# A change to a kernel

A Trainium2 kernel in Tile. Each change is traced through the code before it is run; then its result is given, and at the end why.

## The inputs

From the reference program:

~~~python
D_MODEL = 1024
BATCH = 1
SEQ = 512
DEPTH = 2
GRID_W = 64
CTX_LEN = 256
N_MIXERS = 2
NA_HEADS = 16
NA_HEAD_DIM = D_MODEL // NA_HEADS
NA_KH_MAX = 8
NA_KW = 16
NA_KB = 2 * NA_KW
NA_NCB = GRID_W // NA_KW
SG_CHUNK = 128
SG_HALF = 3 * D_MODEL
SG_GROUP_CH = 128
SG_GROUPS = SG_HALF // SG_GROUP_CH
MLP_HIDDEN = 4 * D_MODEL
N_ATTN_LAYERS = (DEPTH + N_MIXERS - 1) // N_MIXERS
N_SG_LAYERS = DEPTH // N_MIXERS
EPS = 1e-6
NEG_INF = -1e30
kernel_name = "hybrid_natten_gmlp_dit_prefix"
_drawn_inputs = setup_inputs
def setup_inputs(seed: int = 0) -> dict:
    key = jax.random.key(seed)
    ks = jax.random.split(key, 24)
    f32 = jnp.float32
    nrm = lambda k, shape, s: jax.random.normal(k, shape, f32) * s
    D = D_MODEL
    return {
        "x": nrm(ks[0], (BATCH, SEQ, D), 1.0),
        "c": nrm(ks[1], (BATCH, D), 1.0),
        "ctx": nrm(ks[2], (BATCH, CTX_LEN, D), 1.0),
        "c_ctx": nrm(ks[3], (D,), 1.0),
        "ada_w": nrm(ks[4], (DEPTH, D, 6 * D), 0.5 * D ** -0.5),
        "ada_b": nrm(ks[5], (DEPTH, 6 * D), 0.02),
        "norm1_g": 1.0 + nrm(ks[6], (DEPTH, D), 0.02),
        "norm2_g": 1.0 + nrm(ks[7], (DEPTH, D), 0.02),
        "mlp_w1": nrm(ks[8], (DEPTH, D, MLP_HIDDEN), D ** -0.5),
        "mlp_w2": nrm(ks[9], (DEPTH, MLP_HIDDEN, D), MLP_HIDDEN ** -0.5),
        "na_w_qkv": nrm(ks[10], (N_ATTN_LAYERS, D, 3 * D), D ** -0.5),
        "na_q_norm": 1.0 + nrm(ks[11], (N_ATTN_LAYERS, NA_HEAD_DIM), 0.02),
        "na_k_norm": 1.0 + nrm(ks[12], (N_ATTN_LAYERS, NA_HEAD_DIM), 0.02),
        "na_rpb": nrm(ks[13], (N_ATTN_LAYERS, NA_HEADS, 2 * NA_KH_MAX - 1, 2 * NA_KW - 1), 0.02),
        "na_w_o": nrm(ks[14], (N_ATTN_LAYERS, D, D), D ** -0.5),
        "sg_w_in": nrm(ks[15], (N_SG_LAYERS, D, 2 * SG_HALF), D ** -0.5),
        "sg_b_in": nrm(ks[16], (N_SG_LAYERS, 2 * SG_HALF), 0.02),
        "sg_ln_g": 1.0 + nrm(ks[17], (N_SG_LAYERS, SG_HALF), 0.02),
        "sg_ln_b": nrm(ks[18], (N_SG_LAYERS, SG_HALF), 0.02),
        "sg_w_s": nrm(ks[19], (N_SG_LAYERS, SG_GROUPS, SG_CHUNK, SG_CHUNK), SG_CHUNK ** -0.5),
        "sg_b_s": 1.0 + nrm(ks[20], (N_SG_LAYERS, SG_GROUPS, SG_CHUNK), 0.02),
        "sg_w_o": nrm(ks[21], (N_SG_LAYERS, SG_HALF, D), SG_HALF ** -0.5),
    }
def setup_inputs(seed=0):
    import zlib
    import numpy as np
    out = dict(_drawn_inputs(seed))
    spreads = {}
    factors = {'norm1_g': 8.0,
     'norm2_g': 4.423,
     'na_q_norm': 8.0,
     'na_k_norm': 8.0,
     'na_rpb': 26.619,
     'sg_b_in': 8.0,
     'sg_ln_g': 32.915,
     'sg_ln_b': 35.32,
     'sg_b_s': 34.1}
    for name, (base, spread) in spreads.items():
        noise = np.random.default_rng([zlib.crc32(name.encode()), seed]).standard_normal(out[name].shape)
        drawn = base * np.exp(spread * noise) if base else spread * noise
        out[name] = __import__('jax').numpy.asarray(drawn.astype(out[name].dtype))
    for name, factor in factors.items():
        out[name] = (out[name] * factor).astype(out[name].dtype)
    return out
~~~

## The kernel

This version passes the check below.

~~~python
from contextlib import ExitStack
import numpy as np
import concourse.bass as bass
import concourse.tile as tile
from concourse import mybir
from concourse.masks import make_identity
from concourse._compat import with_exitstack
F32 = mybir.dt.float32
F32R = mybir.dt.float32r
AF = mybir.ActivationFunctionType
ALU = mybir.AluOpType
AX = mybir.AxisListType
PSUM = bass.MemoryType.PSUM
P = 128
D = 1024
KC = D // P
T = 512
TC = 256
NPAIR = 8
HID = 4096
SGH = 3072
NG = 24
EPS = 1e-6
UNIT = 1536
KOFF = (0, 1, 3, 4)
COL_N1 = (0, 16)
COL_N2 = (8, 24)
COL_ADAB = 32
COL_BINU = 128
COL_CC = 152
NCOLS = 168
SECTIONS = [("qkv", NPAIR * KC, 384), ("o", KC * NPAIR, P),
            ("1a0", 128, P), ("2a0", 128, P), ("1a1", 128, P), ("2a1", 128, P),
            ("v", 6 * KC, 512),
            ("u0", 48, P), ("s0", 48, P), ("u1", 48, P), ("s1", 48, P),
            ("u2", 48, P), ("s2", 48, P), ("u3", 48, P), ("s3", 48, P),
            ("1b0", 128, P), ("2b0", 128, P), ("1b1", 128, P), ("2b1", 128, P)]
COLUMNS = sum(n * w for _, n, w in SECTIONS)
class Weights:
    def __init__(self, nc, raw_pool, pool, wall, ahead=2):
        self.nc, self.raw_pool, self.pool, self.ahead, self.wall = nc, raw_pool, pool, ahead, wall
        self.first, self.width = {}, {}
        c = 0
        for key, n, w in SECTIONS:
            self.first[key], self.width[key] = c, w
            c += n * w
        self.tiles = {}
        self.raw = {}
        self.loaded = self.done = 0
        self.more, self.parts = None, 4
    def load(self, unit, note=lambda i: None):
        while self.loaded <= min(unit, self.wall.shape[0] - 1):
            raw = self.raw_pool.tile([P, UNIT], F32, tag="raw", bufs=2, name="raw")
            note(self.nc.sync.dma_start(out=raw, in_=self.wall[self.loaded]))
            self.raw[self.loaded] = raw
            self.loaded += 1
    def casts(self, act, vec):
        self.load(self.done)
        raw = self.raw.pop(self.done)
        pool = self.more if self.more is not None and self.done % 4 == 3 else self.pool
        hi = pool.tile([P, UNIT], F32R, tag="whi", name="whi")
        lo = pool.tile([P, UNIT], F32R, tag="wlo", name="wlo")
        self.tiles[self.done] = (hi, lo)
        self.done += 1
        def part(c):
            cs = slice(c, c + UNIT // self.parts)
            act.copy(out=hi[:, cs], in_=raw[:, cs])
            vec.tensor_tensor(out=lo[:, cs], in0=raw[:, cs], in1=hi[:, cs], op=ALU.subtract)
        return [lambda c=c: part(c) for c in range(0, UNIT, UNIT // self.parts)]
    def upto(self, unit):
        while self.done <= min(unit, self.wall.shape[0] - 1):
            for part in self.casts(self.nc.scalar, self.nc.vector):
                part()
    def get(self, key, i):
        w = self.width[key]
        u, c = divmod(self.first[key] + i * w, UNIT)
        assert c + w <= UNIT
        self.upto(u + self.ahead - 1)
        hi, lo = self.tiles[u]
        return hi[:, c:c + w], lo[:, c:c + w]
@with_exitstack
def backbone_kernel(ctx: ExitStack, tc: tile.TileContext, x0T, xT, cols, ada0, ada1, qknorm, bias_t,
                    wall, wsT, bs, binv, lngb, out):
    nc = tc.nc
    vec, act, pe, pool = nc.vector, nc.scalar, nc.tensor, nc.gpsimd
    const = ctx.enter_context(tc.tile_pool(name="const", bufs=1))
    raw_pool = ctx.enter_context(tc.tile_pool(name="rawp", bufs=2))
    hp = ctx.enter_context(tc.tile_pool(name="hp", bufs=1))
    ps = ctx.enter_context(tc.tile_pool(name="ps", bufs=1, space=PSUM))
    def bank(tag, bufs):
        return ps.tile([P, 512], F32, tag=tag, bufs=bufs, name="ps_" + tag)
    def mm():
        return bank("mm", 3)
    W = Weights(nc, raw_pool, ctx.enter_context(tc.tile_pool(name="wa", bufs=3)), wall)
    ident = const.tile([P, P], F32, name="ident")
    make_identity(nc, ident)
    ones = const.tile([P, P], F32, name="ones")
    vec.memset(ones, 1.0)
    eps = const.tile([P, 1], F32, name="eps")
    vec.memset(eps, EPS)
    col = const.tile([P, NCOLS], F32, name="col")
    mod = const.tile([P, 96], F32, name="mod")
    modc = const.tile([P, 16], F32, name="modc")
    A1 = [const.tile([P, KC], F32, name=f"A1_{l}") for l in range(2)]
    A2 = [const.tile([P, KC], F32, name=f"A2_{l}") for l in range(2)]
    A1c = const.tile([P, KC], F32, name="A1c")
    def mcol(l, v, kc):
        i = (l * 6 + v) * KC + kc
        return mod[:, i:i + 1]
    def mvec(l, v):
        i = (l * 6 + v) * KC
        return mod[:, i:i + KC]
    h_hi = [hp.tile([P, T], F32R, tag=f"hh{k}", name=f"hh{k}") for k in range(KC)]
    h_lo = [hp.tile([P, T], F32R, tag=f"hl{k}", name=f"hl{k}") for k in range(KC)]
    class Norm:
        def __init__(self, sp):
            self.sp = sp
            self.acc = sp.tile([P, T], F32, tag="acc", name="acc")
        def add(self, k, xk, c0, c1, eng):
            a = self.acc[:, c0:c1]
            if k == 0:
                act.activation(out=a, in_=xk[:, c0:c1], func=AF.Square)
            else:
                sq = self.sp.tile([P, c1 - c0], F32, tag=f"sq{c1 - c0}", name="sq")
                act.activation(out=sq, in_=xk[:, c0:c1], func=AF.Square)
                eng.tensor_tensor(out=a, in0=a, in1=sq, op=ALU.add)
        def finish(self, c0, c1):
            w = c1 - c0
            sps = bank("s", 2)
            pe.matmul(sps[:, :w], lhsT=ones, rhs=self.acc[:, c0:c1], start=True, stop=True)
            r = self.sp.tile([P, T], F32, tag="rstd", name="rstd")[:, c0:c1]
            act.activation(out=r, in_=sps[:, :w], func=AF.Sqrt, scale=1.0 / D, bias=eps)
            vec.reciprocal(out=r, in_=r)
            return r
    def modulated(sp, x, r, c0, c1, A, shift, hi, lo):
        for k in range(KC):
            t = sp.tile([P, T // 2], F32, tag="nt", bufs=3, name="nt")
            xk, hk, lk = x[k][:, c0:c1], hi[k][:, c0:c1], lo[k][:, c0:c1]
            if k % 3 == 1:
                pool.tensor_tensor(out=t, in0=xk, in1=r, op=ALU.mult)
                act.activation(out=t, in_=t, func=AF.Identity, scale=A[:, k:k + 1], bias=shift(k))
                act.copy(out=hk, in_=t)
                vec.tensor_tensor(out=lk, in0=t, in1=hk, op=ALU.subtract)
            else:
                vec.scalar_tensor_tensor(out=t, in0=xk, scalar=A[:, k:k + 1], in1=r, op0=ALU.mult, op1=ALU.mult)
                act.activation(out=hk, in_=t, func=AF.Identity, bias=shift(k))
                vec.scalar_tensor_tensor(out=lk, in0=t, scalar=shift(k), in1=hk, op0=ALU.add, op1=ALU.subtract)
    in_order = tc.keep_in_program_order
    class InOrder:
        def __init__(self, engine):
            self.engine = engine
        def __getattr__(self, name):
            f = getattr(self.engine, name)
            return lambda *a, **k: in_order(f(*a, **k))
    HALVES = ((0, T // 2), (T // 2, T))
    def products(o, terms, start, stop, shared=False, eng=pe):
        n = len(terms) * 3
        i = 0
        for (ah, al), (bh, bl) in terms:
            for a, b in ((ah, bh), (ah, bl), (al, bh)):
                eng.matmul(o, lhsT=a, rhs=b, start=start and i == 0, stop=stop and i == n - 1,
                           skip_group_check=shared)
                i += 1
    def qkv_products(o, t, w, k, begin=True, shared=False, eng=pe):
        if t < 4:
            s = slice(t * P, (t + 1) * P)
            products(o[:, :384], [((h_hi[k][:, s], h_lo[k][:, s]), w)], begin and k == 0, k == KC - 1,
                     eng=eng)
        else:
            s = slice((t - 4) * P, (t - 3) * P)
            products(o[:, :256], [((hc_hi[k][:, s], hc_lo[k][:, s]), (w[0][:, P:], w[1][:, P:]))],
                     begin and k == 0, k == KC - 1, shared, eng)
    act.dma_start(out=col, in_=cols)
    cb_pool = ExitStack()
    cbp = cb_pool.enter_context(tc.tile_pool(name="cbp", bufs=1, side="right"))
    cb = cbp.tile([P, D], F32, name="cb")
    gain = const.tile([P, 2, 64], F32, name="gain")
    kgain = const.tile([P, 64], F32, name="kgain")
    hc_stack = ExitStack()
    hcp = hc_stack.enter_context(tc.tile_pool(name="hcp", bufs=1))
    hc_hi = [hcp.tile([P, TC], F32R, name=f"hch{k}") for k in range(KC)]
    hc_lo = [hcp.tile([P, TC], F32R, name=f"hcl{k}") for k in range(KC)]
    def gains(o, scale, n0):
        vec.scalar_tensor_tensor(out=o, in0=scale, scalar=1.0, in1=col[:, n0:n0 + KC],
                                 op0=ALU.add, op1=ALU.mult)
    pre_stack = ExitStack()
    pre = pre_stack.enter_context(tc.tile_pool(name="pre", bufs=1))
    cc = pre.tile([P, KC, 32], F32, name="cc")
    vec.memset(cc, 0.0)
    act.activation(out=cc[:, :, :2], in_=col[:, COL_CC:COL_CC + 16].rearrange("p (k i) -> p k i", i=2), func=AF.Silu)
    o0 = [mm(), mm(), mm(), bank("o", 1)]
    oc = bank("t", 2)
    o0 += [oc[:, :256], oc[:, 256:]]
    with pre_stack:
        x0l = pre.tile([P, KC, T], F32, name="x0l")
        x0c = pre.tile([P, KC, TC], F32, name="x0c")
        rl = pre.tile([P, T], F32, name="rl")
        rc = pre.tile([P, TC], F32, name="rc")
        junk = pre.tile([P, 1], F32, name="junk")
        x0 = [x0l[:, :, :TC], x0l[:, :, TC:], x0c]
        pe_, vec_, act_ = InOrder(pe), InOrder(vec), InOrder(act)
        def squares(i):
            sq = pre.tile([P, KC, TC], F32, tag="psq", bufs=2, name="psq")
            for ks in (slice(0, KC // 2), slice(KC // 2, KC)):
                act_.activation(out=sq[:, ks], in_=x0[i][:, ks], func=AF.Square)
            return sq
        def fold(sq):
            h = KC // 2
            vec_.tensor_tensor(out=sq[:, :h], in0=sq[:, :h], in1=sq[:, h:], op=ALU.add)
        def total(sq, n):
            sps = bank("s", 2)
            for k in range(n):
                pe_.matmul(sps[:, :TC], lhsT=ones, rhs=sq[:, k], start=k == 0, stop=k == n - 1)
            return sps[:, :TC]
        def root(total, rr):
            act_.activation(out=rr, in_=total, func=AF.Sqrt, scale=1.0 / D, bias=eps)
            vec_.reciprocal(out=rr, in_=rr)
        def ada_load(g):
            aw = []
            for k in range(0, KC, 4):
                a = pre.tile([P, 4, 2, 256], F32, tag="aw", bufs=6, name="aw")
                for j in range(4):
                    src = ada0[k + j].rearrange("p (s c) -> p s c", s=2)[:, :, g * 256:(g + 1) * 256]
                    in_order(nc.sync.dma_start(out=a[:, j], in_=src))
                aw.append(a)
            return aw
        def ada_rows(g, aw):
            r = bank("s", 2)
            for k in range(KC):
                for n in range(4):
                    ns = slice(32 * n, 32 * n + 32)
                    pe_.matmul(r[ns, :P], lhsT=cc[:, k], rhs=aw[k // 4][:, k % 4, n // 2, (n % 2) * P:(n % 2 + 1) * P],
                              start=k == 0, stop=k == KC - 1, tile_position=(0, 32 * n))
            row = pre.tile([P, P], F32, tag="row", bufs=2, name="row")
            act_.copy(out=row, in_=r[:, :P])
            return row
        def ada_cols(g, row):
            tp = bank("t", 2)
            pe_.transpose(tp[:, :P], row, ident)
            tpv = tp[:, :P].rearrange("p (s c i) -> p s c i", s=2, c=2)
            def two(ap):
                return ap.rearrange("p (s c) -> p s c", s=2)[:, :, 2 * g:2 * g + 2]
            gs = slice(2 * g, 2 * g + 2)
            for m, A, i in ((mod[:, 0:16], A1[0], 0), (modc, A1c, 1)):
                vec_.tensor_tensor(out=two(m), in0=tpv[:, :, :, i], in1=two(col[:, COL_ADAB:COL_ADAB + 16]), op=ALU.add)
                vec_.scalar_tensor_tensor(out=A[:, gs], in0=m[:, KC + 2 * g:KC + 2 * g + 2], scalar=1.0,
                                         in1=col[:, COL_N1[0] + 2 * g:COL_N1[0] + 2 * g + 2],
                                         op0=ALU.add, op1=ALU.mult)
        lat = (x0l, rl, h_hi, h_lo, A1[0], mod)
        con = (x0c, rc, hc_hi, hc_lo, A1c, modc)
        def chunks(g, tokens, first=(), then=()):
            xs, rr, hi, lo, A, B = tokens
            ks = (2 * g, 2 * g + 1)
            ts = [pre.tile([P, T], F32, tag="h32", bufs=3, name="h32")[:, :rr.shape[-1]] for k in ks]
            for step in first:
                step()
            for k, t in zip(ks, ts):
                vec_.scalar_tensor_tensor(out=t, in0=xs[:, k], scalar=A[:, k:k + 1], in1=rr, op0=ALU.mult, op1=ALU.mult)
                act_.activation(out=hi[k], in_=t, func=AF.Identity, bias=B[:, k:k + 1])
            for k, t in zip(ks, ts):
                vec_.scalar_tensor_tensor(out=lo[k], in0=t, scalar=B[:, k:k + 1], in1=hi[k], op0=ALU.add, op1=ALU.subtract)
            for step in then:
                step()
        def lat_products(k, ts=range(4)):
            for t in ts:
                qkv_products(o0[t], t, W.get("qkv", k), k, eng=pe_)
        def con_products(g):
            for k in (2 * g, 2 * g + 1):
                for t in (4, 5):
                    qkv_products(o0[t], t, W.get("qkv", k), k, begin=t != 5, shared=True, eng=pe_)
        W.ahead = 1
        act_.activation(out=junk, in_=eps, func=AF.Sqrt)
        in_order(nc.sync.dma_start(out=x0[0], in_=x0T[0]))
        in_order(nc.sync.dma_start(out=x0[1], in_=x0T[1]))
        aw = [ada_load(0)]
        W.load(0, in_order)
        aw.append(ada_load(1))
        in_order(nc.sync.dma_start(out=x0[2], in_=x0T[2]))
        W.load(1, in_order)
        aw.append(ada_load(2))
        aw.append(ada_load(3))
        for n in range(2):
            o = bank("s", 2)
            for i in range(4):
                pe_.matmul(o[:, i * P:(i + 1) * P], lhsT=cc[:, 4 * n + i, 0:1].broadcast_to([P, P]), rhs=ident,
                           start=True, stop=True)
            act_.copy(out=cb[:, n * 512:(n + 1) * 512], in_=o)
        sa = squares(0)
        ta = total(sa, KC)
        sb = squares(1)
        fold(sb)
        tb = total(sb, KC // 2)
        root(ta, rl[:, :TC])
        root(tb, rl[:, TC:])
        row = ada_rows(0, aw[0])
        cast = W.casts(act_, vec_)
        cast[0]()
        ada_cols(0, row)
        chunks(0, lat, (), cast[1:])
        sc = squares(2)
        fold(sc)
        lat_products(0)
        row = ada_rows(1, aw[1])
        lat_products(1, range(2))
        ada_cols(1, row)
        lat_products(1, range(2, 4))
        chunks(1, lat)
        tc_ = total(sc, KC // 2)
        root(tc_, rc)
        cast = W.casts(act_, vec_)
        for step in cast:
            step()
        lat_products(2)
        chunks(0, con)
        row = ada_rows(2, aw[2])
        lat_products(3, range(2))
        ada_cols(2, row)
        lat_products(3, range(2, 4))
        chunks(1, con)
        con_products(0)
        chunks(2, lat)
        con_products(1)
        lat_products(4)
        row = ada_rows(3, aw[3])
        chunks(2, con)
        lat_products(5, range(2))
        ada_cols(3, row)
        lat_products(5, range(2, 4))
        con_products(2)
        chunks(3, lat)
        lat_products(6)
        for step in W.casts(act_, vec_):
            step()
        lat_products(7)
        chunks(3, con)
        con_products(3)
        for step in W.casts(act_, vec_):
            step()
        W.ahead = 2
        act.dma_start(out=gain[:, 0], in_=qknorm[0].partition_broadcast(P))
        act.dma_start(out=gain[:, 1], in_=qknorm[0].partition_broadcast(P))
        act.dma_start(out=kgain, in_=qknorm[1].partition_broadcast(P))
        vec.tensor_scalar(out=kgain, in0=kgain, scalar1=0.125, scalar2=None, op0=ALU.mult)
        vec.tensor_tensor(out=gain, in0=gain, in1=kgain.unsqueeze(1).broadcast_to([P, 2, 64]), op=ALU.mult)
    ap_stack = ExitStack()
    otp = ap_stack.enter_context(tc.tile_pool(name="otp", bufs=1, side="right", reuse_waits="tile"))
    OT = [otp.tile([P, T], F32, tag=f"ot{p}", name=f"ot{p}") for p in range(NPAIR - 1)]
    at_stack = ExitStack()
    aq = at_stack.enter_context(tc.tile_pool(name="aq", bufs=1, reuse_waits="tile"))
    at = at_stack.enter_context(tc.tile_pool(name="at", bufs=1, reuse_waits="tile"))
    def ada_block(i):
        idx = 16 + i
        a = cbp.tile([P, D], F32, tag="adaraw", name="adaraw")
        nc.sync.dma_start(out=a, in_=ada1[i])
        vec.tensor_tensor_reduce(out=a, in0=a, in1=cb, scale=1.0, scalar=0.0, op0=ALU.mult, op1=ALU.add,
                                 accum_out=mod[:, idx:idx + 1])
        if idx % KC == KC - 1:
            s = idx - KC + 1
            vec.tensor_tensor(out=mod[:, s:s + KC], in0=mod[:, s:s + KC],
                              in1=col[:, COL_ADAB + s:COL_ADAB + s + KC], op=ALU.add)
            l, v = divmod(idx // KC, 6)
            if v == 1:
                gains(A1[l], mvec(l, 1), COL_N1[l])
            if v == 4:
                gains(A2[l], mvec(l, 4), COL_N2[l])
    NPB = 8
    NV = [3, 3, 3, 3, 3, 3]
    vv = [[at.tile([P, 256], F32R, name=f"vv{b}_{t}") for b in range(NV[t])] for t in range(6)]
    pbuf = [at.tile([P, 640], F32, name=f"pb{i}") for i in range(NPB)]
    for b in pbuf:
        pool.memset(b.rearrange("p (s k) -> p s k", s=2)[:, :, :64], 0.0)
    bt = at.tile([P, 5, 256], F32, name="bt")
    pool.memset(bt[:, 4], 0.0)
    pairs = {}
    pe_ = InOrder(pe)
    RAW_BUFS = (2, 1, 2)
    def evict(p, t, o):
        st = pairs.setdefault(p, {"raw": {}})
        if "ss" not in st:
            st["ss"] = aq.tile([P, 20], F32, tag="ss", bufs=2, name="ss")
        n, s0 = (256, t * 4) if t < 4 else (128, 16 + (t - 4) * 2)
        i = t // 2
        if i not in st["raw"]:
            st["raw"][i] = aq.tile([P, 2, n], F32, tag=f"raw{i}", bufs=RAW_BUFS[i], name=f"raw{i}")
        sq = aq.tile([P, 256], F32, tag="sqa", bufs=2, name="sqa")
        act.activation(out=sq[:, :n], in_=o[:, :n], func=AF.Square)
        act.copy(out=st["raw"][i][:, t % 2], in_=o[:, :n])
        ov = o[:, n:n + 128].rearrange("p (h d) -> p h d", h=2)
        vx = vv[t][p % NV[t]].rearrange("p (x d) -> p x d", d=64)
        vhv, vlv = vx[:, 0:4:3], vx[:, 1:3]
        act.copy(out=vhv, in_=ov)
        vec.tensor_tensor(out=vlv, in0=ov, in1=vhv, op=ALU.subtract)
        last = vec.reduce_sum(st["ss"][:, s0:s0 + n // 64], sq[:, :n].rearrange("p (h d) -> p h d", d=64),
                              axis=AX.X)
        if p > 0 and t < 4 and 4 * (p - 1) + t < 24:
            with tc.issue_after(last.ins):
                ada_block(4 * (p - 1) + t)
    def a_steps(p, ts):
        open_ = {}
        def step(t, k):
            if k == 0:
                open_[t] = mm()
            qkv_products(open_[t], t, W.get("qkv", p * KC + k), k, eng=pe_)
            if k == KC - 1:
                evict(p, t, open_[t])
        return [lambda t=t, k=k: step(t, k) for t in ts for k in range(KC)]
    def f_steps(p):
        def norm():
            st = pairs[p]
            ss, raw = st["ss"], st["raw"]
            act.activation(out=ss, in_=ss, func=AF.Sqrt, scale=1.0 / 64, bias=eps)
            vec.reciprocal(out=ss, in_=ss)
            for i, n in ((2, 4), (0, 8), (1, 8)):
                rv = raw[i].rearrange("p t (h d) -> p (t h) d", d=64)
                vec.tensor_tensor(out=rv, in0=rv, in1=ss[:, 8 * i:8 * i + n].unsqueeze(2).broadcast_to([P, n, 64]),
                                  op=ALU.mult)
            for r in (raw[0], raw[1]):
                pool.tensor_tensor(out=r[:, :, :P], in0=r[:, :, :P],
                                   in1=gain.rearrange("p h d -> p (h d)").unsqueeze(1).broadcast_to([P, 2, P]),
                                   op=ALU.mult)
        def split(srcs):
            tb = bank("t", 2)
            n = len(srcs) * P
            for i, s in enumerate(srcs):
                pe_.transpose(tb[:, i * P:(i + 1) * P], s, ident)
            hi = aq.tile([P, T], F32R, tag="th", bufs=2, name="th")[:, :n]
            lo = aq.tile([P, T], F32R, tag="tl", bufs=2, name="tl")[:, :n]
            act.copy(out=hi, in_=tb[:, :n])
            vec.tensor_tensor(out=lo, in0=tb[:, :n], in1=hi, op=ALU.subtract)
            return hi, lo
        def keys(context):
            if context:
                pairs[p]["qk"] = [[aq.tile([P, n], F32R, tag=f"{w}_{h}", name=f"{w}_{h}") for h in range(2)]
                                  for w, n in (("q1", T), ("q2", T), ("kk", 960))]
            raw, kk = pairs[p]["raw"], pairs[p]["qk"][2]
            cs = slice(T, T + TC) if context else slice(0, T)
            hi, lo = split([raw[2][:, t, :] for t in range(2)] if context else
                           [raw[t // 2][:, t % 2, P:] for t in range(4)])
            for h in range(2):
                s = slice(64 * h, 64 * h + 64)
                nc.sync.dma_start(out=kk[h][:64, cs].bitcast(F32), in_=hi[s].bitcast(F32))
                nc.sync.dma_start(out=kk[h][64:, cs].bitcast(F32), in_=lo[s].bitcast(F32))
        def queries():
            raw, (q1, q2, _) = pairs[p]["raw"], pairs[p]["qk"]
            hi, lo = split([raw[t // 2][:, t % 2, :P] for t in range(4)])
            for h in range(2):
                s = slice(64 * h, 64 * h + 64)
                nc.sync.dma_start(out=q1[h][:64].bitcast(F32), in_=hi[s].bitcast(F32))
                nc.sync.dma_start(out=q1[h][64:].bitcast(F32), in_=lo[s].bitcast(F32))
                nc.sync.dma_start(out=q2[h][:64].bitcast(F32), in_=lo[s].bitcast(F32))
                nc.sync.dma_start(out=q2[h][64:].bitcast(F32), in_=hi[s].bitcast(F32))
        return [norm, lambda: keys(True), lambda: keys(False), queries]
    def both(kk, j):
        a = 64 * KOFF[j]
        if a == 0:
            return kk[:, :T + TC].rearrange("p (s k) -> p s k", k=256)[:, 0:3:2]
        return kk[:, a:a + 2 * (T - a)].rearrange("p (s k) -> p s k", s=2)[:, :, :256]
    def s_steps(n):
        p, h = divmod(n, 2)
        sm = []
        def step(j):
            q1, q2, kk = (a[h] for a in pairs[p]["qk"])
            if j == 0:
                nc.sync.dma_start(out=bt[:, :4], in_=bias_t[n])
                sm.append(at.tile([P, 3, 4], F32, tag="sm", bufs=2, name="sm"))
            m = sm[0]
            pb = pbuf[(4 * n + j) % NPB].rearrange("p (s k) -> p s k", s=2)[:, :, 64:]
            s = bank("s", 2)
            js = slice(j * P, (j + 1) * P)
            keys = both(kk, j)
            pe_.matmul(s, lhsT=q1[:, js], rhs=keys, start=True, stop=False)
            pe_.matmul(s, lhsT=q2[:, js], rhs=keys, start=False, stop=True)
            jc = slice(j, j + 1)
            vec.tensor_tensor_reduce(out=pb, in0=s.rearrange("p (s k) -> p s k", s=2), in1=bt[:, j:5:4 - j], scale=-1.0,
                                     scalar=3e38, op0=ALU.add, op1=ALU.min, accum_out=m[:, 0, jc])
            act.activation(out=pb, in_=pb, func=AF.Exp, scale=-1.0, bias=m[:, 0, jc], accum_out=m[:, 1, jc])
            if j == 3:
                vec.reciprocal(out=m[:, 2], in_=m[:, 1])
                for i in range(4):
                    pb = pbuf[(4 * n + i) % NPB]
                    pool.tensor_scalar(out=pb[:, 64:], in0=pb[:, 64:], scalar1=m[:, 2, i:i + 1], scalar2=0.0,
                                       op0=ALU.mult, op1=ALU.add)
        return [lambda j=j: step(j) for j in range(4)]
    KEY_TILES = ((4, [(j, 384) for j in range(4)]), (5, [(j, 512) for j in range(4)]),
                 (0, [(0, 64), (1, 0)]), (1, [(0, 192), (1, 128), (2, 0)]),
                 (2, [(1, 256), (2, 128), (3, 64)]), (3, [(2, 256), (3, 192)]))
    oh, ol = h_hi, h_lo
    def rowmajor(ap):
        return ap.rearrange("p (r g c) -> p g r c", r=8, g=8)
    def v_steps(n):
        p, h = divmod(n, 2)
        vs = slice(128 * h, 128 * h + 128)
        split, o = {}, []
        def turn(i):
            kt, blocks = KEY_TILES[i]
            tb = bank("t", 2)
            cs = slice(blocks[0][0] * P, (blocks[-1][0] + 1) * P)
            for j, c0 in blocks:
                pe_.transpose(tb[:, j * P:(j + 1) * P], pbuf[(4 * n + j) % NPB][:, c0:c0 + P], ident)
            ph = at.tile([P, T], F32R, tag="ph", bufs=2, name="ph")
            pl = at.tile([P, T], F32R, tag="pl", bufs=2, name="pl")
            act.copy(out=ph[:, cs], in_=tb[:, cs])
            vec.tensor_tensor(out=pl[:, cs], in0=tb[:, cs], in1=ph[:, cs], op=ALU.subtract)
            split[i] = ph[:, cs], pl[:, cs], cs
        def multiply(i):
            if i == 0:
                o.append(bank("o", 1))
            kt = KEY_TILES[i][0]
            ph, pl, cs = split[i]
            for a, part in enumerate((ph, pl)):
                pe_.matmul(o[0][:, cs], lhsT=vv[kt][p % NV[kt]][:, vs], rhs=part, start=i == 0 and a == 0,
                           stop=i == 5 and a == 1)
        def grid(ap):
            return ap.rearrange("p (g r c) -> p g r c", g=8, r=8)
        def finish():
            main, other = slice(64 * h, 64 * h + 64), slice(64 - 64 * h, 128 - 64 * h)
            side = at.tile([P, T], F32, tag="side", bufs=1, name="side")[main]
            act.copy(out=side, in_=o[0][other])
            if p < NPAIR - 1:
                vec.tensor_tensor(out=rowmajor(OT[p][main]), in0=grid(o[0][main]), in1=grid(side), op=ALU.add)
            else:
                vec.tensor_tensor(out=side, in0=o[0][main], in1=side, op=ALU.add)
                act.copy(out=rowmajor(oh[p][main]), in_=grid(side))
                vec.tensor_tensor(out=rowmajor(ol[p][main]), in0=grid(side), in1=rowmajor(oh[p][main]), op=ALU.subtract)
        def step(i):
            if i > 1:
                multiply(i - 2)
            if i < 6:
                turn(i)
            if i == 7:
                finish()
        return [lambda i=i: step(i) for i in range(8)]
    def weave(main, fill):
        for i, e in enumerate(main):
            e()
            for f in fill[i * len(fill) // len(main):(i + 1) * len(fill) // len(main)]:
                f()
    def order(names, **steps):
        return [steps[n[0]][int(n[1:])] for n in names.split() if int(n[1:]) < len(steps[n[0]])]
    def o_halves(k):
        act.copy(out=oh[k], in_=OT[k])
        vec.tensor_tensor(out=ol[k], in0=OT[k], in1=oh[k], op=ALU.subtract)
    o_open = {}
    def o_steps(ms, ks):
        def step(m, k):
            if k == 0:
                o_open[m] = mm() if m < 3 else bank("s", 2)
            products(o_open[m], [(W.get("o", m * NPAIR + k), (oh[k], ol[k]))], k == 0, k == NPAIR - 1, eng=pe_)
        return [lambda m=m, k=k: step(m, k) for k in ks for m in ms]
    for t in range(6):
        evict(0, t, o0[t])
    f = f_steps(0)
    f[0]()
    a = a_steps(1, (0, 1, 4))
    weave([lambda: None, f[1], f[2], f[3]], a[:12] + a[12:])
    for p in range(NPAIR):
        s = s_steps(2 * p)
        v = v_steps(2 * p - 1) if p else []
        if p + 1 < NPAIR:
            fill = a_steps(p + 1, (5, 2, 3))
        else:
            fill = o_steps(range(3), range(2, 5))
        weave(order("s0 v0 v1 s1 v2 s2 v3 v4 s3 v5 v6 v7", s=s, v=v), fill)
        s = s_steps(2 * p + 1)
        v = v_steps(2 * p)
        if p + 1 < NPAIR:
            f = f_steps(p + 1)
            if p + 2 < NPAIR:
                fill = a_steps(p + 2, (0, 1, 4))
            else:
                for k in range(6):
                    o_halves(k)
                fill = o_steps(range(3), range(2))
            weave(order("f0 s0 v0 v1 s1 f1 v2 s2 v3 f2 v4 s3 v5 f3 v6 v7", s=s, v=v, f=f), fill)
        else:
            o_halves(6)
            weave(order("s0 s1 v0 v1 s2 s3 v2 v3 v4 v5 v6 v7", s=s, v=v), o_steps(range(3), range(5, 7)))
    W.ahead = 1
    weave(v_steps(2 * NPAIR - 1), o_steps((3,), range(7)))
    for f in o_steps(range(4), (7,)):
        f()
    W.ahead = 2
    at_stack.close()
    hc_stack.close()
    W.more = ctx.enter_context(tc.tile_pool(name="wb", bufs=1, reuse_waits="tile"))
    banks = [3]
    def mm():
        i = banks[0] % 6
        banks[0] += 1
        return bank(*(("mm", 3), ("mm", 3), ("mm", 3), ("t", 2), ("t", 2), ("o", 1))[i])
    xp = ctx.enter_context(tc.tile_pool(name="xp", bufs=1, reuse_waits="tile"))
    xall = xp.tile([P, KC, T], F32, name="xall")
    for i in range(2):
        ks = slice(i * KC // 2, (i + 1) * KC // 2)
        nc.sync.dma_start(out=xall[:, ks], in_=xT[:, ks])
    x = [xall[:, k] for k in range(KC)]
    def normed(nm, A, shift):
        def go(c0, c1):
            r = nm.finish(c0, c1)
            modulated(xp, x, r, c0, c1, A, shift, h_hi, h_lo)
        return go
    def residual(sec, K, hi, lo, gate, opened=(), tail=0, nm=None, then=None, dst=None):
        def wts(m):
            return [W.get(sec, m * K + k) for k in range(K)]
        def update(m, o, c0, c1, eng):
            vec.scalar_tensor_tensor(out=x[m][:, c0:c1], in0=o[:, c0:c1], scalar=gate(m), in1=x[m][:, c0:c1],
                                     op0=ALU.mult, op1=ALU.add)
            if nm is not None:
                nm.add(m, x[m], c0, c1, eng)
            if dst is not None:
                act.dma_start(out=dst[m][:, c0:c1], in_=x[m][:, c0:c1])
        for m in opened:
            update(m, opened[m], 0, T, pool)
        for m in range(len(opened), KC - tail):
            o = mm()
            w = wts(m)
            products(o, [(w[k], (hi[k], lo[k])) for k in range(K)], True, True)
            update(m, o, 0, T, pool)
        if tail:
            ms = range(KC - tail, KC)
            w = {m: wts(m) for m in ms}
            o = {m: mm() for m in ms}
            for c0, c1 in HALVES:
                for m in ms:
                    products(o[m][:, c0:c1], [(w[m][k], (hi[k][:, c0:c1], lo[k][:, c0:c1])) for k in range(K)],
                             True, True)
                    update(m, o[m], c0, c1, vec)
                if then is not None:
                    then(c0, c1)
    nm = Norm(xp)
    residual("o", NPAIR, oh, ol, lambda m: mcol(0, 2, m), o_open, tail=3, nm=nm,
             then=normed(nm, A2[0], lambda k: mcol(0, 3, k)))
    ap_stack.close()
    def mlp(l, s, ada_from, ada_to, nm, then, dst):
        with tc.tile_pool(name=f"mlp{l}", bufs=1, reuse_waits="tile") as sp:
            nxt = ada_from
            for half in range(2):
                hh, hl = [], []
                sec = f"1{s}{half}"
                def hidden(m, o):
                    r = sp.tile([P, T], F32, tag="relu", bufs=2, name="relu")
                    act.activation(out=r, in_=o, func=AF.Relu)
                    vec.scalar_tensor_tensor(out=r, in0=o, scalar=0.0, in1=r, op0=ALU.max, op1=ALU.mult)
                    a = sp.tile([P, T], F32R, tag=f"mh{m}", name=f"mh{m}")
                    b = sp.tile([P, T], F32R, tag=f"ml{m}", name=f"ml{m}")
                    act.copy(out=a, in_=r)
                    last = vec.tensor_tensor(out=b, in0=r, in1=a, op=ALU.subtract)
                    hh.append(a), hl.append(b)
                    return last
                lead = 4 if half == 0 else 0
                w = [[W.get(sec, m * KC + k) for k in range(KC)] for m in range(lead)]
                o = [mm() for m in range(lead)]
                if lead:
                    for c0, c1 in HALVES:
                        for k in range(KC):
                            for m in range(lead):
                                products(o[m][:, c0:c1], [(w[m][k], (h_hi[k][:, c0:c1], h_lo[k][:, c0:c1]))],
                                         k == 0, k == KC - 1)
                for m in range(16):
                    if m < lead:
                        om = o[m]
                    else:
                        wm = [W.get(sec, m * KC + k) for k in range(KC)]
                        om = mm()
                        products(om, [(wm[k], (h_hi[k], h_lo[k])) for k in range(KC)], True, True)
                    last = hidden(m, om)
                    for _ in range(2):
                        if nxt < ada_to:
                            with tc.issue_after(last.ins):
                                ada_block(nxt)
                            nxt += 1
                fin = half == 1
                residual(f"2{s}{half}", 16, hh, hl, lambda m: mcol(l, 5, m), tail=2 if fin else 0,
                         nm=nm if fin else None, then=then if fin else None, dst=dst if fin else None)
    nm = Norm(xp)
    mlp(0, "a", 24, 80, nm, normed(nm, A1[1], lambda k: mcol(1, 0, k)), None)
    cb_pool.close()
    with tc.tile_pool(name="sg", bufs=1, reuse_waits="tile") as sp:
        v = sp.tile([P, 4, SGH], F32, name="v")
        stats = [sp.tile([P, 6, 6], F32, name=f"st{n}") for n in range(4)]
        mv = sp.tile([P, 4, 2], F32, name="mv")
        rs = sp.tile([P, 4], F32, name="rs")
        for b in range(6):
            w = [W.get("v", b * KC + k) for k in range(KC)]
            bb = sp.tile([P, 512], F32, tag="bc", bufs=2, name="bc")
            act.dma_start(out=bb, in_=binv[b].partition_broadcast(P))
            for n in range(4):
                ns = slice(n * P, (n + 1) * P)
                o = mm()
                products(o, [((h_hi[k][:, ns], h_lo[k][:, ns]), w[k]) for k in range(KC)], True, True)
                vs = v[:, n, b * 512:(b + 1) * 512]
                vec.tensor_tensor(out=vs, in0=o, in1=bb, op=ALU.add)
                act.activation(out=vs, in_=vs, func=AF.Gelu)
                vec.bn_stats(out=stats[n][:, b], in_=vs)
        for n in range(4):
            vec.bn_aggr(out=mv[:, n], in_=stats[n])
        act.activation(out=rs, in_=mv[:, :, 1], func=AF.Sqrt, bias=eps)
        vec.reciprocal(out=rs, in_=rs)
        nmr = sp.tile([P, 4], F32, name="nmr")
        vec.scalar_tensor_tensor(out=nmr, in0=mv[:, :, 0], scalar=-1.0, in1=rs, op0=ALU.mult, op1=ALU.mult)
        def layer_norm(b):
            gl = sp.tile([P, 512], F32, tag="bc", bufs=2, name="bc")
            act.dma_start(out=gl, in_=lngb[b].partition_broadcast(P))
            gb, lb = gl[:, :256], gl[:, 256:]
            vs = v[:, :, b * 256:(b + 1) * 256]
            for n in range(4):
                act.activation(out=vs[:, n], in_=vs[:, n], func=AF.Identity, scale=rs[:, n:n + 1],
                               bias=nmr[:, n:n + 1])
            vec.tensor_tensor(out=vs, in0=vs, in1=gb.unsqueeze(1).broadcast_to([P, 4, 256]), op=ALU.mult)
            (vec if b == 0 else pool).tensor_tensor(out=vs, in0=vs, in1=lb.unsqueeze(1).broadcast_to([P, 4, 256]), op=ALU.add)
        layer_norm(0)
        nm = Norm(xp)
        for part in range(4):
            gh, gl = [], []
            for i in range(6):
                g = part * 6 + i
                if g % 2 == 0 and g < NG - 2:
                    layer_norm(g // 2 + 1)
                bsb = sp.tile([P, P], F32, tag="bsb", bufs=2, name="bsb")
                act.dma_start(out=bsb, in_=bs[g].partition_broadcast(P))
                ws = sp.tile([P, P], F32, tag="ws", bufs=2, name="ws")
                act.dma_start(out=ws, in_=wsT[g])
                o = mm()
                w = [W.get(f"u{part}", i * KC + k) for k in range(KC)]
                products(o, [(w[k], (h_hi[k], h_lo[k])) for k in range(KC)], True, True)
                u = sp.tile([P, T], F32, tag="u", bufs=3, name="u")
                act.activation(out=u, in_=o, func=AF.Gelu, bias=col[:, COL_BINU + g:COL_BINU + g + 1])
                s = bank("s", 2)
                for n in range(4):
                    pe.matmul(s[:, n * P:(n + 1) * P], lhsT=v[:, n, g * P:(g + 1) * P], rhs=ws,
                              start=True, stop=True)
                gt = sp.tile([P, T], F32, tag="gt", bufs=1, name="gt")
                vec.tensor_tensor(out=gt.rearrange("p (n t) -> p n t", n=4),
                                  in0=s.rearrange("p (n t) -> p n t", n=4),
                                  in1=bsb.unsqueeze(1).broadcast_to([P, 4, P]), op=ALU.add)
                vec.tensor_tensor(out=u, in0=u, in1=gt, op=ALU.mult)
                a = sp.tile([P, T], F32R, tag=f"gh{i}", name=f"gh{i}")
                b = sp.tile([P, T], F32R, tag=f"gl{i}", name=f"gl{i}")
                act.copy(out=a, in_=u)
                vec.tensor_tensor(out=b, in0=u, in1=a, op=ALU.subtract)
                gh.append(a), gl.append(b)
            fin = part == 3
            residual(f"s{part}", 6, gh, gl, lambda m: mcol(1, 2, m), tail=5 if fin else 0,
                     nm=nm if fin else None,
                     then=normed(nm, A2[1], lambda k: mcol(1, 3, k)) if fin else None)
    mlp(1, "b", 80, 80, None, None, out)
def _token_order():
    t = np.arange(T).reshape(8, 8, 8)
    return t.transpose(1, 0, 2).reshape(-1)
def _stationary(w):
    k, m = w.shape
    return w.reshape(k // P, P, m // P, P).transpose(2, 0, 1, 3).reshape(-1, P, P)
def _wall(f):
    p = {"qkv": f["na_w_qkv"][0].reshape(KC, P, 3, NPAIR, P).transpose(3, 0, 1, 2, 4).reshape(-1, P, 384),
         "o": _stationary(f["na_w_o"][0])}
    for l, s in ((0, "a"), (1, "b")):
        for h in range(2):
            cut = slice(h * HID // 2, (h + 1) * HID // 2)
            p[f"1{s}{h}"] = _stationary(f["mlp_w1"][l][:, cut])
            p[f"2{s}{h}"] = _stationary(f["mlp_w2"][l][cut])
    win = f["sg_w_in"][0]
    p["v"] = win[:, SGH:].reshape(KC, P, 6, 512).transpose(2, 0, 1, 3).reshape(-1, P, 512)
    for t in range(4):
        cut = slice(t * SGH // 4, (t + 1) * SGH // 4)
        p[f"u{t}"] = _stationary(win[:, cut])
        p[f"s{t}"] = _stationary(f["sg_w_o"][0][cut])
    flat = np.concatenate([p[k].transpose(1, 0, 2).reshape(P, -1) for k, _, _ in SECTIONS], 1)
    pad = -COLUMNS % UNIT
    flat = np.concatenate([flat, np.zeros((P, pad), flat.dtype)], 1)
    return flat.reshape(P, -1, UNIT).transpose(1, 0, 2)
def _bias(rpb):
    j = np.arange(4)[:, None, None]
    qt = np.arange(P)[None, :, None]
    kt = np.arange(256)[None, None, :]
    qcol = 16 * j + 8 * (qt // 64) + qt % 8
    qrow = (qt // 8) % 8
    kcol = 8 * (np.array(KOFF)[:, None, None] + kt // 64) + kt % 8
    krow = (kt // 8) % 8
    w0 = np.clip(qcol - 8, 0, 48)
    valid = (kcol >= w0) & (kcol < w0 + 16)
    rr = np.broadcast_to(krow - qrow + 7, valid.shape)
    cr = np.clip(kcol - qcol + 15, 0, 30)
    b = rpb[:, rr, cr]
    b = np.where(valid[None], b, np.float32(-1e30)).astype(rpb.dtype, copy=False)
    return b.transpose(0, 2, 1, 3)
def _arrange(i):
    f = {k: np.asarray(v) for k, v in i.items()}
    order = _token_order()
    a = {}
    xk = f["x"][0].T.reshape(KC, P, T)
    a["xT"] = xk.transpose(1, 0, 2)
    x0 = xk[:, :, order]
    a["ctxT"] = f["ctx"][0].T.reshape(KC, P, TC)
    a["x0T"] = np.stack([v.transpose(1, 0, 2) for v in (x0[:, :, :TC], x0[:, :, TC:], a.pop("ctxT"))], 0)
    def colv(v):
        return v.reshape(-1, P).T
    a["cols"] = np.concatenate(
        [colv(f["norm1_g"][0]), colv(f["norm2_g"][0]), colv(f["norm1_g"][1]), colv(f["norm2_g"][1]),
         colv(f["ada_b"].reshape(-1)), colv(f["sg_b_in"][0, :SGH]),
         np.stack([colv(f["c"][0]), colv(f["c_ctx"])], -1).reshape(P, 16)], 1)
    a["ada0"] = f["ada_w"][0, :, :2 * D].reshape(KC, P, 2 * D)
    rest = np.concatenate([f["ada_w"][0, :, 2 * D:], f["ada_w"][1]], 1)
    a["ada1"] = rest.T.reshape(-1, P, D)
    a["qknorm"] = np.concatenate([f["na_q_norm"], f["na_k_norm"]], 0)
    a["bias_t"] = _bias(f["na_rpb"][0])
    a["wall"] = _wall(f)
    a["wsT"] = f["sg_w_s"][0].transpose(0, 2, 1)
    a["bs"] = f["sg_b_s"][0]
    a["binv"] = f["sg_b_in"][0, SGH:].reshape(6, 512)
    a["lngb"] = np.concatenate([f["sg_ln_g"][0].reshape(12, 256), f["sg_ln_b"][0].reshape(12, 256)], 1)
    return {k: np.ascontiguousarray(v) for k, v in a.items()}
_ORDER = ["x0T", "xT", "cols", "ada0", "ada1", "qknorm", "bias_t", "wall", "wsT", "bs", "binv", "lngb"]
def kernel(**inputs):
    import concourse.bacc as _bacc
    from concourse.bass_utils import run_bass_kernel_spmd as _run
    arrays = _arrange(inputs)
    nc = _bacc.Bacc("TRN2", target_bir_lowering=False, num_devices=1)
    args = [nc.dram_tensor(k, arrays[k].shape, mybir.dt.from_np(arrays[k].dtype), kind="ExternalInput").ap()
            for k in _ORDER]
    args.append(nc.dram_tensor("out", (KC, P, T), F32, kind="ExternalOutput").ap())
    with tile.TileContext(nc) as tc:
        backbone_kernel(tc, *args)
    r = _run(nc, [arrays], core_ids=[0])
    got = np.asarray(r.results[0]["out"]).reshape(D, T)
    return np.ascontiguousarray(got.T)[None]
~~~

## The check

Each version is built for the chip and then run in the instruction-level simulator with its race detector on. The run must end, and the outputs must be finite and agree with the reference within bounds. A version can fail by a data race, a semaphore race, a deadlock, NaN or inf, wrong values, a read of memory that it has not written, or a refusal by the build. The simulator fills memory that was never written with NaN and refuses most reads of bytes that still belong to an earlier tile. Tile gives a tile its slot at its first write; tiles of one tag take their slots in the order in which the code first writes them, while other ready work may be reordered; a deadlock over slots is found when the kernel is built. The race detector takes semaphore waits and drains, with what follows from them, as order. Queue order serves between TensorE's matmuls and transposes, except in the row-tile case below; on another engine it does not order a compute instruction's write after an earlier compute instruction's read, whatever the distance. It also counts as data races, when nothing orders them, two engines on one PSUM bank and 32-partition quadrant, reads included; two matmuls from different row tiles of one tiling mode into one bank and quadrant; and two Pool instructions in which different Q7 cores both read or both write the same 16 partitions, the cores being counted from each operand's start partition. A wait on an engine's compute instruction covers its earlier compute instructions. Most reads of SBUF or PSUM bytes last written under another tensor's name are refused, padding included.

## Change 1, to the kernel above

~~~diff
--- before.py
+++ after.py
@@ -551,27 +551,29 @@
         evict(0, t, o0[t])
     f = f_steps(0)
     f[0]()
-    a = a_steps(1, (0, 1, 4))
-    weave([lambda: None, f[1], f[2], f[3]], a[:12] + a[12:])
+    a = a_steps(1, (0, 1, 4, 5))
+    weave([lambda: None, f[1], f[2], f[3]], a)
     for p in range(NPAIR):
         s = s_steps(2 * p)
         v = v_steps(2 * p - 1) if p else []
-        if p + 1 < NPAIR:
-            fill = a_steps(p + 1, (5, 2, 3))
+        f = f_steps(p + 1) if p + 1 < NPAIR else []
+        if p + 2 < NPAIR:
+            fill = a_steps(p + 1, (2, 3)) + a_steps(p + 2, (0,))
+        elif p + 1 < NPAIR:
+            fill = a_steps(p + 1, (2, 3))
         else:
             fill = o_steps(range(3), range(2, 5))
-        weave(order("s0 v0 v1 s1 v2 s2 v3 v4 s3 v5 v6 v7", s=s, v=v), fill)
+        weave(order("s0 v0 v1 s1 v2 v3 s2 f0 v4 s3 v5 f1 v6 v7", s=s, v=v, f=f), fill)
         s = s_steps(2 * p + 1)
         v = v_steps(2 * p)
         if p + 1 < NPAIR:
-            f = f_steps(p + 1)
             if p + 2 < NPAIR:
-                fill = a_steps(p + 2, (0, 1, 4))
+                fill = a_steps(p + 2, (1, 4, 5))
             else:
                 for k in range(6):
                     o_halves(k)
                 fill = o_steps(range(3), range(2))
-            weave(order("f0 s0 v0 v1 s1 f1 v2 s2 v3 f2 v4 s3 v5 f3 v6 v7", s=s, v=v, f=f), fill)
+            weave(order("s0 f2 v0 v1 s1 f3 v2 v3 s2 v4 s3 v5 v6 v7", s=s, v=v, f=f), fill)
         else:
             o_halves(6)
             weave(order("s0 s1 v0 v1 s2 s3 v2 v3 v4 v5 v6 v7", s=s, v=v), o_steps(range(3), range(5, 7)))
~~~

### Trace

1. The hunk, line by line.
 - `a_steps(1, (0, 1, 4, 5))`: token tile 5 of pair 1 moves before the loop. It touches `mm` banks, tag `raw2` and `vv[5]`.
 - `weave([lambda: None, f[1], f[2], f[3]], a)`: 32 fill steps instead of 24.
 - `f = f_steps(p + 1)` moves to the first half of a trip.
 - The first-half fill becomes `a_steps(p+1,(2,3)) + a_steps(p+2,(0,))`, and for p = 6 only `(2,3)`.
 - The first-half order gains `f0` after `s2` and `f1` after `s3 v5`. It touches `ss`, `raw0..2`, `q1_h`, `q2_h`, `kk_h`, `th`, `tl` and the `t` banks.
 - The second-half fill becomes `a_steps(p+2,(1,4,5))`, and the order becomes `s0 f2 v0 v1 s1 f3 v2 v3 s2 v4 s3 v5 v6 v7`.

2. Opening weave. Each of the four main entries takes 8 fill steps: tile 0 after the empty entry, tile 1 after `f[1]`, tile 4 after `f[2]`, tile 5 after `f[3]`. `raw0` and `raw2` have two slots (`RAW_BUFS = (2, 1, 2)`), so pair 1 lies beside pair 0. `raw1` has one slot, but tile 2 of pair 1 is evicted only in the loop, after pair 0's `queries`. These slots close.

3. Does tile 0 of pair p+2 overwrite a `vv[0]` buffer that is still to be read? `vv[t][p % NV[t]]` with `NV` 3 puts pair p+2 on the buffer of pair p-1, which `v_steps(2p-1)` reads in the same half. For p = 1 there are 14 main entries and 24 fill steps. The last entry, `v7`, is followed by `fill[22:24]`, so the evict at step 23 is traced after every multiply. In the second half, tiles 1, 4 and 5 come after `v_steps(2p-1)` altogether. Closed.

4. Is `norm` (`f0`) traced after all six evictions of pair p+1? For p = 0, `v` is empty, and `order` drops its names, leaving `s0 s1 s2 f0 s3 f1`: 6 entries, 24 fill steps, 4 each. Before `f0` the fill has run steps 0 to 11. Tile 2 is steps 0–7 and tile 3 is steps 8–15, so `evict(1, 3, ...)` comes at step 15, behind `f0`.
 `norm` runs `act.activation(out=ss, in_=ss, func=AF.Sqrt ...)` over all 20 columns. Tile 3 writes columns 12–15 through `s0 = t * 4`, later. It also multiplies all of `raw[1]`, whose half `[:, 1]` comes from tile 3.
 So pair 1's `ss` (second slot, first use) is read in columns that nobody has written under that name. For p = 1, `f0` is entry 7 of 14 and 7*24//14 = 12 steps have run: the same lack. For p = 6, 7*16//14 = 8 steps have run, and tile 3 has not begun. This fault is certain whenever the kernel reaches execution.

5. Now the slots of `f1`. `keys(True)` makes new `q1`, `q2` and `kk` tiles with tags `kk_0`, `kk_1` in `aq`, which has `bufs=1`. Their first writes are the sync DMAs. In trip p = 0, `f1` for pair 1 comes in the first half, after `s3` of head 0. The old `kk_0` has had its last read by then.
 The old `kk_1` is still to be read by `s_steps(1)`, through `kk = a[h]` with h = 1, in all four steps of the second half. So `nc.sync.dma_start(out=kk[1][:64, cs] ...)` cannot get its slot until `s3` of head 1 has run on the tensor engine.
 That wait alone is not a cycle. The next question is what stands between.

6. What does the blocked DMA hold? It reads `hi` and `lo` from `split`, tags `th` and `tl`, `bufs=2`. In pair 1 `f1` takes a slot A, `f2` a slot B, and `f3` slot A again. `f2` can run: its transposes go to a `t` bank, its copies go to B, and its `t` bank is freed by `act.copy` and the subtract. Only its DMAs into `kk_1` wait.
 `f3` is `queries`: four `pe_.transpose` into a `t` bank, then `act.copy(out=hi, in_=tb[:, :n])`. That copy is the first write of the third `th` tile, so it needs slot A. Slot A is freed only when `f1`'s DMA into `kk_1` has read it, which waits for `s3` of head 1.

7. Does anything in front of `s3` need `f3`'s copy? The second half runs `s0 f2 v0 v1 s1 f3 v2 v3 s2 v4 s3`. The `t` banks have two slots, taken in code order: `v1`, `f3`, `v2`, `v3` each take one through `bank("t", 2)`. `f3` keeps its bank until its copy and subtract have read it. `v2` takes the other, and `v3`'s turn needs `f3`'s bank.
 All of these transposes and the score matmuls go through `pe_ = InOrder(pe)`, so `v3`'s transposes stand before the matmuls of `s2` and `s3`. The chain closes:
 - `s3` of head 1 waits for `v3`'s transpose by tensor-engine order;
 - `v3`'s transpose waits for `f3`'s `t` bank;
 - `f3`'s copy waits for slot A of `th`;
 - slot A waits for `f1`'s DMA into `kk_1`;
 - that DMA waits for `s3` of head 1.

8. Could the scheduler escape by reordering? The links are first-write order within the tags `th` and `t`, the single slot of `kk_1`, data flow, and kept program order on the tensor engine. None of these is free. Engine choice does not matter either, since the copy and the subtract are on fixed engines.
 In the earlier order `f1` followed `s1` and `f3` followed `s3`. There `s3` needed only `f1`'s and `f2`'s copies, which fit the two `th` slots, so that wait resolved. Moving `f3` ahead of `s3` removes the allowance.

9. Remaining places. The `o_steps` fill for p = 6 and 7 is unchanged. `oh`/`ol` for k 0–5 are made by `o_halves` after `a_steps` of pair 7 has been traced, and `h_hi` reads come before that. `mm` has three banks, and at most one `a_steps` tile is open at a time. Nothing new is found here. No operand or engine changes.

10. Weighing. Two faults are certain: the unwritten `ss` and `raw1` reads of step 4, and the slot cycle of step 7 in trip p = 0. The read is met only when instructions execute. The cycle is over slots, which is found while the kernel is built, so it should be met first. The forecast is a deadlock, with the unwritten read as the next failure behind it.

Verdict before the run: it deadlocks (chance of passing: 2 in 100).

### Result

The version read memory that it had not written, or went out of bounds.

~~~text
RuntimeError: Attempt to read data for sbuf tensor ss_799 (id: 148) accessed memory that's potentially conflicting with
  - cc_132 (line 188, id: 52)
~~~

## Trying a fix

Step 4: `ss_799`, id 148, is likely pair 1's `ss`, read by `f0` before tile 3's `evict`; its unwritten columns still belong to the earlier `cc_132`, line 188, id 52. All 16 fill steps must precede `f0`. Step 7's `f3` also goes back behind `s3`.

~~~diff
--- before.py
+++ after.py
@@ -559,10 +559,11 @@
         f = f_steps(p + 1) if p + 1 < NPAIR else []
         if p + 2 < NPAIR:
-            fill = a_steps(p + 1, (2, 3)) + a_steps(p + 2, (0,))
+            fill, late = a_steps(p + 1, (2, 3)), a_steps(p + 2, (0,))
         elif p + 1 < NPAIR:
-            fill = a_steps(p + 1, (2, 3))
+            fill, late = a_steps(p + 1, (2, 3)), []
         else:
-            fill = o_steps(range(3), range(2, 5))
-        weave(order("s0 v0 v1 s1 v2 v3 s2 f0 v4 s3 v5 f1 v6 v7", s=s, v=v, f=f), fill)
+            fill, late = o_steps(range(3), range(2, 5)), []
+        weave(order("s0 v0 v1 s1 v2 v3 s2 v4 s3 v5", s=s, v=v), fill)
+        weave(order("f0 v6 f1 v7", v=v, f=f), late)
         s = s_steps(2 * p + 1)
         v = v_steps(2 * p)
@@ -574,5 +575,5 @@
                     o_halves(k)
                 fill = o_steps(range(3), range(2))
-            weave(order("s0 f2 v0 v1 s1 f3 v2 v3 s2 v4 s3 v5 v6 v7", s=s, v=v, f=f), fill)
+            weave(order("s0 f2 v0 v1 s1 v2 v3 s2 v4 s3 v5 f3 v6 v7", s=s, v=v, f=f), fill)
         else:
             o_halves(6)
~~~

The first weave now ends with tile 3's `evict` in every trip that has a pair p + 1, so `norm` reads twenty written `ss` columns and a whole `raw1`. With `f3` behind `s3`, only two `th` slots are needed before `s3`. No tile grows. The remaining risk is `f1`'s early `kk_1` DMA, which waits through the second half while the `bt` load must pass it on the sync queue. A pass is likelier than not. Chance of passing: 77 in 100.

The patched version passed the check.

The run confirms that all six evictions before `norm` cure the read; the patched version was not run on a chip. It gives up part of the change: `f0` and `f1` come later in the first half, though still there, and `f3` returns behind `s3` of head 1. No run tested that second move alone, and the failing version had already been built with `f3` in front, so its need is not proven. The `bt` risk did not materialise.

## Why change 1 failed

A step that reads a whole tile must be traced after every step that fills a part of it. Tile orders accesses by the code's order, so it cannot make `norm` wait for an `evict` that comes later. Before the change, `f0` opened the second half, after a first-half fill that held all of tiles 5, 2 and 3.

A chip would be harmed too (not run). By the code, `evict` writes `raw[1][:, 1]` after `norm` has multiplied it, so 128 tokens keep unnormalised keys and queries in pairs 1 to 7.

The trace in hindsight. Step 4 found the cause with the right counts. The fault lies in steps 7 and 8, and in step 10, which ranked a deadlock first. Step 7 says "`v3`'s turn needs `f3`'s bank". That assumes the two `t` slots rotate. Tile takes a slot from the free pool: while `f3` holds one bank, `v2` releases the other once `act.copy` and the subtract have read it, and `v3`, then `v4`, can take that one.

The copies for `v2` and `v3` go through plain `act` and `vec`, which are not wrapped in `InOrder`, so they may pass `f3`'s blocked copy. Then `s3` of head 1 runs, `kk_1` is released and the chain dissolves. Step 8's "None of these is free" is false for the `t` link, and its closing claim that moving `f3` ahead of `s3` removes the allowance falls with it. The first run agrees: the kernel was built and failed on a read. The patched version puts `f3` behind `s3` of head 1, so its pass says nothing more about the supposed cycle.

To carry over. When a step that reduces or scales a whole tile moves earlier in a woven schedule, count the fill steps run before it against the last step that writes any part it reads; that part need not be the tile's last columns. Before calling a slot cycle, check whether another slot of the tag becomes free, since slots need not rotate.
